# A change to a kernel

A Trainium2 kernel in Tile. Each change is traced through the code before it is run; then its result is given, and at the end why.

## The inputs

From the reference program:

~~~python
D_MODEL = 1024
BATCH = 1
SEQ = 1024
DEPTH = 1
DEC_BATCH = 8
DEC_SEQ = 4
PAST_LEN = 8192
PAGE_SIZE = 128
D_PLE = 256
MIX_A = 512
MIX_B = 512
N_HEADS_A = 4
HEAD_DIM_A = MIX_A // N_HEADS_A
CONV_W = 4
CHUNK_A = 64
S5_GROUP = 16
N_GROUPS_B = MIX_B // S5_GROUP
S5_STATE = 64
EPS = 1e-6
IN_COLS = 3 * MIX_A + 2 * N_HEADS_A + 2 * MIX_B
SPLIT_IDX = (MIX_A, 2 * MIX_A, 3 * MIX_A, 3 * MIX_A + N_HEADS_A,
             3 * MIX_A + 2 * N_HEADS_A, 3 * MIX_A + 2 * N_HEADS_A + MIX_B)
kernel_name = 'hymba_mlstm_s5_decode_step'
_first_inputs = setup_inputs
_narrow_inputs = setup_inputs
~~~

The reference program's inputs, by name, type and shape:

~~~text
x_prompt: float32 [1, 1024, 1024]
x_sample: float32 [8, 4, 1024]
p_prompt: float32 [1, 1, 1024, 256]
p_sample: float32 [1, 8, 4, 256]
state_mlstm_C: float32 [1, 8, 4, 128, 128]
state_mlstm_n: float32 [1, 8, 4, 128]
state_mlstm_m: float32 [1, 8, 4]
state_conv: float32 [1, 8, 3, 512]
state_s5_re: float32 [1, 8, 32, 64]
state_s5_im: float32 [1, 8, 32, 64]
ln_mix: float32 [1, 1024]
w_in: float32 [1, 1024, 2568]
b_igate: float32 [1, 4]
b_fgate: float32 [1, 4]
conv_w: float32 [1, 4, 512]
conv_b: float32 [1, 512]
w_q: float32 [1, 4, 128, 128]
w_k: float32 [1, 4, 128, 128]
w_v: float32 [1, 4, 128, 128]
ln_head: float32 [1, 512]
skip_a: float32 [1, 512]
s5_lam_re: float32 [1, 32, 64]
s5_lam_im: float32 [1, 32, 64]
s5_log_dt: float32 [1, 32, 64]
s5_B_re: float32 [1, 32, 64, 16]
s5_B_im: float32 [1, 32, 64, 16]
s5_C_re: float32 [1, 32, 16, 64]
s5_C_im: float32 [1, 32, 16, 64]
s5_D: float32 [1, 512]
w_glu: float32 [1, 512, 512]
b_glu: float32 [1, 512]
w_out: float32 [1, 1024, 1024]
w_ple: float32 [1, 256, 1024]
ln_ple: float32 [1, 1024]
w_ple_gate: float32 [1, 1024, 1024]
ln_final: float32 [1024]
~~~

## The kernel

This version passes the check below. Parts that the changes do not touch are left out, as marked.

~~~python
from contextlib import ExitStack
import concourse.bass as bass
import concourse.tile as tile
from concourse import mybir
from concourse.masks import make_identity
from concourse._compat import with_exitstack
F32 = mybir.dt.float32
F32R = mybir.dt.float32r
AF = mybir.ActivationFunctionType
ALU = mybir.AluOpType
MUL, ADD, SUB, MAX, MIN = ALU.mult, ALU.add, ALU.subtract, ALU.max, ALU.min
EPS = 1e-6
# ... lines 13 to 20 left out
CH = ((0, 384), (384, 384), (768, 288))
SLOT = 1056
@with_exitstack
def tile_hymba(ctx: ExitStack, tc: tile.TileContext, d: dict, o: list):
    nc = tc.nc
    (y_p, y_s, o_pC, o_pn, o_pm, o_pconv, o_pre, o_pim, o_sC, o_sn, o_sm, o_sconv, o_sre, o_sim) = o
    V, A, G, T = nc.vector, nc.scalar, nc.gpsimd, nc.tensor
    def dma(out, in_):
        nc.sync.dma_start(out, in_)
    def bcast(vec, n, parts=128):
        return bass.AP(tensor=vec.tensor, offset=vec.offset, ap=[[0, parts], [1, n]])
    const = ctx.enter_context(tc.tile_pool(name="const", bufs=1))
    dram = ctx.enter_context(tc.tile_pool(name="dram", bufs=1, space=bass.MemoryType.DRAM))
    ident = const.tile([128, 128], F32, name="ident")
    make_identity(nc, ident)
    mhalf = const.tile([128, 16], F32, name="mhalf")
    G.memset(mhalf, -0.5)
    ebase = const.tile([128, 32], F32, name="ebase")
    G.memset(ebase, E1)
    cols = const.tile([128, 112], F32, name="cols")
    def rsqrt(out, in_, scale, eps, tmp):
        n = in_.shape[-1]
        p = in_.shape[0]
        V.tensor_scalar(tmp, in_, scale, eps, op0=MUL, op1=ADD)
        G.tensor_tensor(out, tmp, mhalf[:p, :n], op=ALU.pow)
    ph1 = ExitStack()
    d_z = dram.tile([8, 128, 1056], F32, name="d_z")
    d_m = dram.tile([8, 128, 1056], F32, name="d_m")
    psum1 = ExitStack()
    psM = psum1.enter_context(tc.tile_pool(name="psM", bufs=3, space=bass.MemoryType.PSUM, reuse_waits="tile"))
    psT = psum1.enter_context(tc.tile_pool(name="psT", bufs=2, space=bass.MemoryType.PSUM, reuse_waits="tile"))
    psS = psum1.enter_context(tc.tile_pool(name="psS", bufs=3, space=bass.MemoryType.PSUM, reuse_waits="tile"))
    def pm(shape, name):
        return psM.tile(shape, F32, tag="mm", name=name)
    def pt(shape, name):
        return psT.tile(shape, F32, tag="tr", name=name)
# ... lines 57 to 64 stand in the diff
    def wtile(src, kk, n, name):
        raw = pw.tile([128, kk, n], F32, tag="wraw", name=f"raw_{name}", bufs=2)
        if isinstance(src, list):
            off = 0
            for s in src:
                w = s.shape[-1]
                dma(raw[:, :, off:off + w], s)
                off += w
        else:
            dma(raw, src)
        hi = pw.tile([128, kk, n], F32R, tag="whi", name=f"hi_{name}", bufs=3)
        lo = pw.tile([128, kk, n], F32R, tag="wlo", name=f"lo_{name}", bufs=3)
        with tc.high_priority():
            A.copy(hi, raw)
            G.tensor_tensor(lo, raw, hi.bitcast(F32), op=SUB)
        return hi, lo
    def mm3(ps, wh, wl, xh, xl, first, last):
        T.matmul(ps, wh, xh, start=first, stop=False)
        T.matmul(ps, wh, xl, start=False, stop=False)
        T.matmul(ps, wl, xh, start=False, stop=last)
    w_in = d["w_in"][0]
    def wcols(c0, n, k0=0, k1=8):
        return w_in[k0 * 128:k1 * 128, c0:c0 + n].rearrange("(k p) m -> p k m", p=128)
    xphase = ExitStack()
    xp = xphase.enter_context(tc.tile_pool(name="xp", bufs=1, side="right", reuse_waits="tile"))
    ln_row = xp.tile([128, 1024], F32, name="ln_row")
    dma(ln_row, bcast(d["ln_mix"], 1024))
    def x_src(i):
        if i < 8:
            return d["x_prompt"][0, i * 128:(i + 1) * 128, :]
        return d["x_sample"].rearrange("b t e -> (b t) e")
    def x_tile(i):
        n = 128 if i < 8 else 32
        xt = xp.tile([128, 1024], F32, tag="xt", name="xt", bufs=3)
        dma(xt[:n], x_src(i))
        xn = xp.tile([128, 1024], F32, tag="xn", name="xn", bufs=2)
# ... lines 101 to 107 left out
        for q in range(2):
# ... lines 109 to 112 left out
            A.copy(hi, tp[:, :, :n])
            V.tensor_tensor(aTl[c][:, 4 * q:4 * q + 4, off:off + n], tp[:, :, :n], hi.bitcast(F32), op=SUB)
    def mtile(hi, lo, evac, name):
        for c, (t0, n) in enumerate(CH):
# ... lines 117 to 119 left out
            with tc.high_priority():
# ... lines 121 to 142 left out
    skp = hcols[:, 4:8]
# ... lines 144 to 150 left out
    mlc1 = mlc
    gates = mlc.tile([128, 8, 9], F32, name="gates")
    G.memset(gates, 0.0)
# ... lines 154 to 157 left out
    def o_half(hh):
# ... lines 159 to 165 left out
        so[hh] = mlc1.tile([128, 8, 256], F32, tag="so", name=f"so{hh}", bufs=1)
        for i in range(9):
# ... lines 168 to 175 left out
            with tc.high_priority():
# ... lines 177 to 185 left out
    s5c = s5x.enter_context(tc.tile_pool(name="s5c", bufs=1, side="right", reuse_waits="tile"))
    s5t = ExitStack()
    s5p = s5t.enter_context(tc.tile_pool(name="s5p", bufs=1, side="right", reuse_waits="tile"))
    def st(n, name):
        return s5c.tile([128, n], F32, name=name)
# ... lines 191 to 193 left out
    G.tensor_tensor(dt, ebase[:, :16], cols[:, 32:48], op=ALU.pow)
    V.tensor_tensor(th, lr, dt, op=MUL)
    G.tensor_tensor(mag, ebase[:, :16], th, op=ALU.pow)
    V.tensor_tensor(th, li, dt, op=MUL)
    kq, rg, t1, t2 = st(16, "kq"), st(16, "rg"), st(16, "t1"), st(16, "t2")
    V.tensor_scalar(kq, th, INV2PI, MAGIC, op0=MUL, op1=ADD)
# ... lines 200 to 206 left out
    A.activation(t1, rg, AF.Sin, scale=0.5)
    V.tensor_tensor(t1, t1, t1, op=MUL)
    V.tensor_scalar(er, t1, -2.0, 1.0, op0=MUL, op1=ADD)
    def normal(r, i):
        V.tensor_tensor(t1, r, r, op=MUL)
        V.tensor_tensor(t2, i, i, op=MUL)
        V.tensor_tensor(t1, t1, t2, op=ADD)
        V.tensor_scalar(t1, t1, -0.5, 1.5, op0=MUL, op1=ADD)
        V.tensor_tensor(r, r, t1, op=MUL)
        V.tensor_tensor(i, i, t1, op=MUL)
    def square(dr, di, r, i):
        V.tensor_tensor(t1, r, r, op=MUL)
        V.tensor_tensor(t2, i, i, op=MUL)
        V.tensor_tensor(dr, t1, t2, op=SUB)
        V.scalar_tensor_tensor(di, r, 2.0, i, op0=MUL, op1=MUL)
# ... lines 222 to 230 left out
    V.tensor_tensor(rho, mag, mag, op=MUL)
    V.tensor_tensor(rho, rho, rho, op=MUL)
    V.tensor_tensor(rho, rho, rho, op=MUL)
# ... lines 234 to 240 left out
    pwr = s5c.tile([128, 16, 9], F32, name="pwr")
    pwi = s5c.tile([128, 16, 9], F32, name="pwi")
# ... lines 243 to 248 left out
    def bc(ap, n):
        return ap.unsqueeze(2).to_broadcast([128, ap.shape[1], n])
# ... lines 251 to 257 left out
    rAr, rAi = s5c.tile([128, 16, 8], F32, name="rAr"), s5c.tile([128, 16, 8], F32, name="rAi")
    rBr, rBi = s5c.tile([128, 16, 16], F32, name="rBr"), s5c.tile([128, 16, 16], F32, name="rBi")
# ... lines 260 to 272 left out
    V.tensor_tensor(den, lr, lr, op=MUL)
    V.tensor_tensor(t1, li, li, op=MUL)
    V.tensor_tensor(den, den, t1, op=ADD)
    V.reciprocal(den, den)
    V.tensor_tensor(t1, xr, lr, op=MUL)
    V.tensor_tensor(t2, ai, li, op=MUL)
    V.tensor_tensor(t1, t1, t2, op=ADD)
    V.tensor_tensor(gr, t1, den, op=MUL)
    V.tensor_tensor(t1, ai, lr, op=MUL)
    V.tensor_tensor(t2, xr, li, op=MUL)
    V.tensor_tensor(t1, t1, t2, op=SUB)
    V.tensor_tensor(gi, t1, den, op=MUL)
    Br = s5p.tile([128, 16, 16], F32, name="Br")
    Bi = s5p.tile([128, 16, 16], F32, name="Bi")
    for t_, s_ in ((Br, "s5_B_re"), (Bi, "s5_B_im")):
        dma(t_, d[s_][0].rearrange("(q g) p c -> (g p) q c", g=2))
    Bbr = s5c.tile([128, 16, 16], F32, name="Bbr")
    Bbi = s5c.tile([128, 16, 16], F32, name="Bbi")
# ... lines 291 to 293 left out
    Bs = s5c.tile([128, 33, 16], F32, name="Bs")
    V.memset(Bs[:, 32, :], 0.0)
    def stack(dst, re, im):
        for g2 in range(2):
            ph = slice(64 * g2, 64 * g2 + 64)
            A.copy(dst(slice(0, 64), g2), re[ph])
            A.copy(dst(slice(64, 128), g2), im[ph])
    stack(lambda ph, g2: Bs[ph, g2:32:2, :], Bbr, Bbi)
    Cr = s5c.tile([128, 16, 16], F32, name="Cr")
    Ci = s5c.tile([128, 16, 16], F32, name="Ci")
    for t_, s_ in ((Cr, "s5_C_re"), (Ci, "s5_C_im")):
        for half in range(2):
# ... lines 306 to 310 left out
            A.copy(t_[:, 8 * half:8 * half + 8, :], tp.rearrange("p (q c) -> p q c", c=16))
    x0r = s5c.tile([128, 8, 16], F32, name="x0r")
    x0i = s5c.tile([128, 8, 16], F32, name="x0i")
    for t_, s_ in ((x0r, "state_s5_re"), (x0i, "state_s5_im")):
        sn_ = s5p.tile([128, 128], F32, tag="cn", name="sn_", bufs=2)
        dma(sn_, d[s_][0].rearrange("b (q g) p -> (b q) (g p)", g=2))
        tp = pt([128, 128], "tpX")
        T.transpose(tp, sn_, ident)
        A.copy(t_.rearrange("p b q -> p (b q)"), tp)
    x0s = s5c.tile([128, 8, 32], F32, name="x0s")
    stack(lambda ph, g2: x0s[ph, :, g2:32:2], x0r, x0i)
    dsel = s5c.tile([128, 16], F32, name="dsel")
# ... lines 323 to 325 left out
    Dt = s5c.tile([128, 8], F32, name="Dt")
# ... lines 327 to 329 left out
    zt = s5p.tile([128, 512], F32, name="zt")
    V.memset(zt, 0.0)
    dK = dram.tile([16, 32, 256], F32, name="dK")
    dma(dK[:, :, 0:128], zt)
    s5t.close()
    s5 = s5x.enter_context(tc.tile_pool(name="s5", bufs=1, side="right", reuse_waits="tile"))
    d_us = [dram.tile([8, 16, 8, 144], F32, name=f"d_us{j}") for j in range(4)]
    d_y = [dram.tile([8, 16, 8, 136], F32, name=f"d_y{j}") for j in range(4)]
    fin = s5c.tile([128, 32], F32, name="fin")
    sfr = s5c.tile([128, 8, 16], F32, name="sfr")
    sfi = s5c.tile([128, 8, 16], F32, name="sfi")
    def s5_x(j):
        hi, lo = wtile(wcols(1544 + 128 * j, 128), 8, 128, f"xs{j}")
        xs = s5c.tile([128, 8, 144], F32, tag="xs", name="xs", bufs=2)
        V.memset(xs[:, 4:8, 0:8], 0.0)
        V.memset(xs[:, 0:4, 136:144], 0.0)
        def evac(c, t0, n, ps):
            n8 = min(n, 1024 - t0)
            A.copy(xs[:, :, 8 + t0 // 8:8 + (t0 + n8) // 8], ps[:, :n8].rearrange("p (k s) -> p s k", s=8))
# ... lines 349 to 355 left out
    def s5_mats(j):
        qs = slice(4 * j, 4 * j + 4)
        wtr = s5.tile([128, 4, 8, 16], F32, tag="wtr", name="wtr")
        wti = s5.tile([128, 4, 8, 16], F32, tag="wti", name="wti")
        u1 = s5.tile([128, 4, 9, 16], F32, tag="u1", name="u1")
        u2 = s5.tile([128, 4, 9, 16], F32, tag="u2", name="u2")
        def p4(ap, n):
            return ap.unsqueeze(3).to_broadcast([128, 4, n, 16])
        def b4(ap, n):
            return ap.unsqueeze(2).to_broadcast([128, 4, n, 16])
        a_r, a_i = p4(pwr[:, qs, 0:8], 8), p4(pwi[:, qs, 0:8], 8)
        cmul(V, wtr, wti, a_r, a_i, b4(Bbr[:, qs], 8), b4(Bbi[:, qs], 8), u1[:, :, :8], u2[:, :, :8])
        WV = []
        for t_, nm in ((wtr, "wvr"), (wti, "wvi")):
            tp = pt([128, 4, 128], "tpW")
            for q in range(4):
                T.transpose(tp[:, q, :], t_[:, q].rearrange("p s c -> p (s c)"), ident)
            w = s5.tile([128, 4, 128], F32, tag=nm, name=nm, bufs=2)
            A.copy(w, tp)
            WV.append(w)
        cs = s5.tile([128, 8, 9, 16], F32, tag="cs", name="cs", bufs=2)
        a_r, a_i = p4(pwr[:, qs], 9), p4(pwi[:, qs], 9)
        c_r, c_i = b4(Cr[:, qs], 9), b4(Ci[:, qs], 9)
        G.tensor_tensor(u1, a_r, c_r, op=MUL)
        G.tensor_tensor(u2, a_i, c_i, op=MUL)
        for g2 in range(2):
            ph = slice(64 * g2, 64 * g2 + 64)
            V.tensor_tensor(cs[0:64, g2:8:2], u1[ph], u2[ph], op=SUB)
        G.tensor_tensor(u1, a_r, c_i, op=MUL)
        G.tensor_tensor(u2, a_i, c_r, op=MUL)
        for g2 in range(2):
            ph = slice(64 * g2, 64 * g2 + 64)
            V.scalar_tensor_tensor(cs[64:128, g2:8:2], u1[ph], -1.0, u2[ph], op0=MUL, op1=SUB)
        kp = pv([128, 2, 128], "kp")
        for gg in range(2):
            for i in range(4):
                g = 4 * gg + i
                T.matmul(kp[32 * i:32 * i + 32, gg, :], Bs[:, 8 * j + g:8 * j + g + 2, :].rearrange("p q c -> p (q c)"),
                         cs[:, g, 0:8, :].rearrange("p t c -> p (t c)"), start=True, stop=True)
        ks = s5.tile([128, 2, 128], F32, tag="ks", name="ks")
        V.tensor_copy(ks, kp)
        for gg in range(2):
            V.scalar_tensor_tensor(ks[:, gg, 0:16], dsel, Dt[:, 2 * j + gg:2 * j + gg + 1], ks[:, gg, 0:16],
                                   op0=MUL, op1=ADD)
        for i in range(4):
            dma(dK[:, 8 * j + i:8 * j + 8:4, 128:256], ks[32 * i:32 * i + 16])
# ... lines 402 to 409 stand in the diff
            return ap.unsqueeze(2).to_broadcast([128, 4, 16, 8])
        def cb(ap):
            return ap.unsqueeze(3).to_broadcast([128, 4, 16, 8])
        cmul(G, rtr, rti, cb(rBr[:, qs]), cb(rBi[:, qs]), fb(rAr[:, qs]), fb(rAi[:, qs]), u3, u4)
        return WV, cs, tz, rtr, rti
    def s5_run(j, mats):
        WV, cs, tz, rtr, rti = mats
        us = s5.tile([128, 8, 144], F32, tag="us", name="us", bufs=1)
        dma(us, d_us[j].rearrange("s c g n -> (s c) g n"))
        y2 = s5.tile([128, 8, 136], F32, tag="y2", name="y2", bufs=1)
        for hh in range(2):
            q0 = 4 * j + 2 * hh
            vr, vi = pv([128, 2, 144], "vr"), pv([128, 2, 144], "vi")
            for v_, w in ((vr, WV[0]), (vi, WV[1])):
                for q in range(2):
                    for g2 in range(2):
                        ph = slice(64 * g2, 64 * g2 + 64)
                        T.matmul(v_[ph, q, :], w[:, 2 * hh + q, ph], us[:, 2 * (2 * hh + q) + g2, :],
                                 start=True, stop=True)
            Rr = rtr[:, 2 * hh:2 * hh + 2].rearrange("p q a b -> p q (a b)")
            Ri = rti[:, 2 * hh:2 * hh + 2].rearrange("p q a b -> p q (a b)")
            w = [s5.tile([128, 2, 128], F32, tag=f"w{i}", name=f"w{i}", bufs=1) for i in range(4)]
            V.tensor_tensor(w[0], vr[:, :, 8:136], Rr, op=MUL)
            V.tensor_tensor(w[1], vi[:, :, 8:136], Ri, op=MUL)
            V.tensor_tensor(w[2], vi[:, :, 8:136], Rr, op=MUL)
            V.tensor_tensor(w[3], vr[:, :, 8:136], Ri, op=MUL)
            A.copy(sfr[:, :, q0:q0 + 2], vr[:, :, 136:144].rearrange("p q b -> p b q"))
            A.copy(sfi[:, :, q0:q0 + 2], vi[:, :, 136:144].rearrange("p q b -> p b q"))
            V.tensor_tensor(w[0], w[0], w[1], op=ADD)
            V.tensor_tensor(w[2], w[2], w[3], op=SUB)
            zr = s5.tile([128, 2, 128], F32, tag="zr", name="zr")
            zi = s5.tile([128, 2, 128], F32, tag="zi", name="zi")
            for z_, w_ in ((zr, w[0]), (zi, w[2])):
                for q in range(2):
                    V.tensor_tensor_scan(z_[:, q, :], rho[:, q0 + q:q0 + q + 1].to_broadcast([128, 128]), w_[:, q, :],
                                         0.0, op0=MUL, op1=ADD)
            xs_ = s5.tile([128, 4, 137], F32, tag="xs_", name="xs_", bufs=2)
            G.memset(xs_[:, :, 8], 0.0)
            G.tensor_copy(xs_[:, :, 0:8], x0s[:, :, 2 * q0:2 * q0 + 4].rearrange("p b g -> p g b"))
            v = [s5.tile([128, 2, 128], F32, tag=f"w{i}", name=f"v{i}", bufs=1) for i in range(4)]
            V.tensor_tensor(v[0], zr, Rr, op=MUL)
            V.tensor_tensor(v[1], zi, Ri, op=MUL)
            G.tensor_tensor(v[2], zr, Ri, op=MUL)
            G.tensor_tensor(v[3], zi, Rr, op=MUL)
            for g2 in range(2):
                ph = slice(64 * g2, 64 * g2 + 64)
                V.tensor_tensor(xs_[0:64, g2:4:2, 9:137], v[0][ph], v[1][ph], op=SUB)
                V.tensor_tensor(xs_[64:128, g2:4:2, 9:137], v[2][ph], v[3][ph], op=ADD)
            A.copy(fin[:, 2 * q0:2 * q0 + 4], xs_[:, :, 136])
            for q in range(2):
                qi = 2 * hh + q
                ps = pv([128, 2, 136], "py")
                for g2 in range(2):
                    g = 2 * qi + g2
                    T.matmul(ps[:, g2, :], tz[:, g, :], us[:, g, 0:136], start=True, stop=False)
                    T.matmul(ps[:, g2, :], cs[:, g, 1:9, :].rearrange("p t c -> p (t c)"), xs_[:, 2 * q + g2, 0:136],
                             start=False, stop=True)
                sq = s5.tile([128, 2, 136], F32, tag="sq", name="sq", bufs=2)
                A.activation(sq, ps, AF.Square)
                V.scalar_tensor_tensor(sq, sq, 1.0 / GC, ps, op0=ADD, op1=MUL)
                A.activation(sq, sq, AF.Tanh, scale=GK * GC)
                V.scalar_tensor_tensor(y2[:, 2 * qi:2 * qi + 2, :], sq, 1.0, ps, op0=ADD, op1=MUL)
        for t in range(8):
            dma(d_y[j][:, :, t, :].rearrange("g c n -> c g n"), y2[16 * t:16 * t + 16])
    def s5_final():
        a4r = pwr[:, :, 4].unsqueeze(1).to_broadcast([128, 8, 16])
        a4i = pwi[:, :, 4].unsqueeze(1).to_broadcast([128, 8, 16])
        f1 = s5c.tile([128, 8, 16], F32, name="f1")
        f2 = s5c.tile([128, 8, 16], F32, name="f2")
        for t_, p_, q_, op in ((sfr, x0r, x0i, SUB), (sfi, x0i, x0r, ADD)):
            V.tensor_tensor(f1, a4r, p_, op=MUL)
            V.tensor_tensor(f2, a4i, q_, op=MUL)
            V.tensor_tensor(f1, f1, f2, op=op)
            V.tensor_tensor(t_, t_, f1, op=ADD)
# ... lines 484 to 490 stand in the diff
        T.transpose(tp, fin, ident)
        ob = s5c.tile([32, 128], F32, name="ob2")
        A.copy(ob, tp)
        dma(o_pre[0, 0], ob[:, 0:64])
        dma(o_pim[0, 0], ob[:, 64:128])
    for j in range(4):
        s5_x(j)
    for j in range(4):
        mats = s5_mats(j)
        s5_run(j, mats)
    s5_final()
    s5x.close()
    def z_tile(c0, idx, name):
        hi, lo = wtile(wcols(c0, 128), 8, 128, name)
        def evac(c, t0, n, ps):
            tz_ = pw.tile([128, 384], F32, tag="ztmp", name="ztmp", bufs=2)
            A.activation(tz_[:, :n], ps[:, :n], AF.Tanh, scale=0.5)
            V.scalar_tensor_tensor(tz_[:, :n], tz_[:, :n], 1.0, ps[:, :n], op0=ADD, op1=MUL)
            dma(d_z[idx, :, t0:t0 + n], tz_[:, :n])
        mtile(hi, lo, evac, name)
    o_half(0)
    colv = mlc.tile([128, 4, 32], F32, name="colv")
    scol = mlc.tile([32, 4, 4], F32, name="scol")
    senm = mlc.tile([128, 1], F32, name="senm")
    d_row = dram.tile([2, 4, 8, 128], F32, name="d_row")
    d_srow = dram.tile([3, 4, 32], F32, name="d_srow")
    cmask = mlc.tile([128, 128], F32, name="cmask")
    gx = ExitStack()
    gp_ = gx.enter_context(tc.tile_pool(name="gatep", bufs=1, reuse_waits="tile"))
    def gt_(shape, name):
        return gp_.tile(shape, F32, name=name)
    G.memset(cmask, 0.0)
    G.affine_select(out=cmask, in_=cmask, pattern=[[1, 128]], compare_op=ALU.is_ge, fill=NEG, base=0,
                    channel_multiplier=-1)
    fx = gates[:, 4:8, :]
    na, uu, zz, ww, pp = (gt_([128, 4, 9], n) for n in ("na", "uu", "zz", "ww", "pp"))
    V.scalar_tensor_tensor(na, fx, -1.0, fx, op0=MUL, op1=MIN)
    A.activation(uu, na, AF.Exp)
    V.tensor_scalar(zz, uu, 2.0, None, op0=ADD)
    V.reciprocal(zz, zz)
    V.tensor_tensor(zz, zz, uu, op=MUL)
    V.tensor_tensor(ww, zz, zz, op=MUL)
# ... lines 533 to 535 left out
    V.scalar_tensor_tensor(pp, pp, 1.0, zz, op0=ADD, op1=MUL)
    lf = gt_([128, 4, 9], "lf")
    V.tensor_scalar(lf, fx, 0.0, None, op0=MIN)
# ... lines 539 to 543 left out
    tp = pt([32, 2, 128], "tpr")
# ... lines 545 to 561 left out
    dma(o_pm[0, 0].unsqueeze(1), mc[:, 8:9])
    mp = gt_([32, 1], "mp")
    dma(mp, mc[:, 0:8])
    V.tensor_scalar(M_, M_, mp, None, op0=MAX)
    V.tensor_tensor(m_, M_, bb_, op=ADD)
    nM = gt_([32, 2, 128], "nM")
    V.tensor_scalar(nM[:, 0, :], M_, -1.0, None, op0=MUL)
    A.activation(nM[:, 1, :], M_, AF.Exp, scale=-1.0, bias=mp)
    dma(d_row.rearrange("x h c t -> (h c) x t"), nM)
# ... lines 571 to 573 left out
    A.activation(wl_, g_, AF.Exp, bias=nML)
    A.activation(en_, m_, AF.Exp, scale=-1.0)
    tp = pt([128, 3, 32], "tpk")
    for i, t_ in enumerate((g_, wl_, en_)):
        T.transpose(tp[:, i, :], t_, ident[:32, :32])
    V.tensor_copy(colv[:, 0:3], tp)
# ... lines 580 to 583 left out
    tp = pt([4, 2, 32], "tps")
    for i in range(2):
        T.transpose(tp[:, i, :], gs[:, i, :], ident[:32, :32])
    V.tensor_copy(sr, tp)
    rs1, rs2 = gt_([4, 8, 4], "rs1"), gt_([4, 8, 4], "rs2")
    V.memset(rs1, 1.0)
    V.memset(rs1[:, :, 0:1], 0.0)
    V.memset(rs2, 0.0)
    V.memset(rs2[:, :, 0:1], NEG)
    m0 = gt_([4, 8], "m0")
    dma(m0, d["state_mlstm_m"][0].rearrange("b h -> h b"))
    sb, sg, sM, sm_ = (gt_([4, 8, 4], n) for n in ("sb", "sg", "sM", "sm_"))
    def fl(ap):
        return ap.rearrange("p b t -> p (b t)")
    V.tensor_tensor_scan(fl(sb), fl(rs1), sr[:, 1, :], 0.0, op0=MUL, op1=ADD)
    V.tensor_tensor(fl(sg), sr[:, 0, :], fl(sb), op=SUB)
    V.tensor_tensor_scan(fl(sM), fl(rs2), fl(sg), NEG, op0=ADD, op1=MAX)
    m0b = m0.unsqueeze(2).to_broadcast([4, 8, 4])
    V.tensor_tensor(sM, sM, m0b, op=MAX)
    V.tensor_tensor(sm_, sM, sb, op=ADD)
    smo = gt_([4, 8], "smo")
    V.tensor_copy(smo, sm_[:, :, 3])
    dma(o_sm[0].rearrange("b h -> h b"), smo)
    srw = gt_([4, 3, 32], "srw")
    sx1, sx2, swl = gt_([4, 8, 4], "sx1"), gt_([4, 8, 4], "sx2"), gt_([4, 8, 4], "swl")
    V.tensor_scalar(srw[:, 0, :], fl(sM), -1.0, None, op0=MUL)
    V.tensor_tensor(sx1, m0b, sM, op=SUB)
    A.activation(srw[:, 1, :], fl(sx1), AF.Exp)
    A.activation(srw[:, 2, :], fl(sm_), AF.Exp, scale=-1.0)
    dma(d_srow.rearrange("x h t -> h x t"), srw)
    V.tensor_tensor(sx2, sg, sM[:, :, 3:4].to_broadcast([4, 8, 4]), op=SUB)
    A.activation(swl, sx2, AF.Exp)
    tp = pt([32, 2, 4], "tpq")
    T.transpose(tp[:, 0, :], fl(sg), ident[:4, :4])
    T.transpose(tp[:, 1, :], fl(swl), ident[:4, :4])
    V.tensor_copy(scol[:, 0:2, :], tp)
    dma(senm, d_srow[2].rearrange("h t -> (h t)").unsqueeze(1))
# ... lines 621 to 628 stand in the diff
        for k2 in range(2):
            wg.append(wtile([d["w_glu"][0][256 * k2:256 * k2 + 256, :].rearrange("(k p) m -> p k m", p=128)], 2, 512, f"wg{k2}"))
        for c, (t0, n) in enumerate(CG):
            k0 = 8 + t0 // 8
            last = n > 256
            yb = ml.tile([128, 4, 8, 32], F32, tag="yb", name="yb", bufs=1)
            if last:
                ysb = ml.tile([128, 4, 4, 8], F32, tag="ysb", name="ysb", bufs=1)
            for j in range(4):
                src = d_y[j].rearrange("g c t n -> (g c) t n")
                dma(yb[:, j, :, 0:32], src[:, :, k0:k0 + 32])
                if last:
                    dma(ysb[:, j], src[:, 0:4, 0:8])
            def views(j):
                out = [(0, 256, yb[:, j, :, 0:32].rearrange("p t n -> p n t"), 8)]
# ... lines 644 to 651 stand in the diff
                    A.activation(h_, v, AF.Copy, scale=0.5)
                    V.scalar_tensor_tensor(yl[:, j, off:off + m].rearrange("p (n t) -> p n t", t=t), v, 0.5,
                                           h_.bitcast(F32), op0=MUL, op1=SUB)
            for j in range(4):
                ps = pm([128, 288], "ps_g")
                for k in range(4):
                    hi, lo = wg[k // 2]
                    mm3(ps[:, :n], hi[:, k % 2, 128 * j:128 * j + 128], lo[:, k % 2, 128 * j:128 * j + 128],
                        yh[:, k, :n], yl[:, k, :n], k == 0, k == 3)
                zg = ml.tile([128, 288], F32, tag="zg", name="zg", bufs=2)
                dma(zg[:, :n], d_z[4 + j, :, t0:t0 + n])
                tg = ml.tile([128, 288], F32, tag="tg", name="tg", bufs=2)
                A.activation(tg[:, :n], ps[:, :n], AF.Tanh, scale=0.5, bias=bgl[:, j:j + 1])
                for off, m, v, t in views(j):
                    tv = tg[:, off:off + m].rearrange("p (n t) -> p n t", t=t)
                    V.scalar_tensor_tensor(tv, tv, 1.0, v, op0=ADD, op1=MUL)
                V.scalar_tensor_tensor(tg[:, :n], tg[:, :n], 0.125, zg[:, :n], op0=MUL, op1=MUL)
                dma(d_m[4 + j, :, t0:t0 + n], tg[:, :n])
    ml2 = ExitStack()
    mlc = ml2.enter_context(tc.tile_pool(name="mlc2", bufs=1, side="right", reuse_waits="tile"))
    wq = mlc.tile([128, 4, 128], F32, name="wq")
    wk = mlc.tile([128, 4, 128], F32, name="wk")
    wv = mlc.tile([128, 4, 128], F32, name="wv")
    for t_, nm in ((wq, "w_q"), (wk, "w_k"), (wv, "w_v")):
        dma(t_, d[nm][0].rearrange("h p e -> p h e"))
    SC = 128.0 ** -0.5
    Gm = mlc.tile([128, 4, 128], F32, name="Gm")
    scT = mlc.tile([128, 4, 24], F32, name="scT")
    gy = ExitStack()
    gq_ = gy.enter_context(tc.tile_pool(name="gq", bufs=1, side="right", reuse_waits="tile"))
    scr = gq_.tile([24, 512], F32, name="scr")
    dma(scr, d["state_conv"][0].rearrange("b j e -> (b j) e"))
    tp = pt([128, 4, 24], "tpv")
    for h in range(4):
        T.transpose(tp[:, h, :], scr[:, 128 * h:128 * h + 128], ident[:24, :24])
    V.tensor_copy(scT, tp)
    for h in range(4):
        tp = pt([128, 2, 128], "tpw")
        T.transpose(tp[:, 0, :], wq[:, h, :], ident)
        T.transpose(tp[:, 1, :], wk[:, h, :], ident)
        wT = gq_.tile([128, 2, 128], F32, tag="wT", name="wT", bufs=2)
        A.copy(wT, tp)
        gps = pv([128, 128], "gps")
        T.matmul(gps, wT[:, 0, :], wT[:, 1, :], start=True, stop=True)
        A.mul(Gm[:, h, :], gps, SC)
    gy.close()
    mx = ExitStack()
    ml = mx.enter_context(tc.tile_pool(name="ml", bufs=1, side="right", reuse_waits="tile"))
    xsm = mlc.tile([128, 4, 8, 7], F32, name="xsm")
    xcs = mlc.tile([128, 4, 32], F32, name="xcs")
    pcn = mlc.tile([128, 4, 27], F32, name="pcn")
# ... lines 703 to 709 stand in the diff
            A.copy(xm[:, 3 + t0:3 + t0 + n8], ps[:, :n8])
            if c == 2:
                V.tensor_copy(xsm[:, h, :, 3:7], ps[:, 256:288].rearrange("p (b t) -> p b t", t=4))
        V.tensor_copy(xsm[:, h, :, 0:3], scT[:, h, :].rearrange("p (b j) -> p b j", j=3))
        mtile(hi, lo, evac, "xm")
# ... lines 715 to 721 stand in the diff
        A.activation(tt_, xc, AF.Tanh)
        V.scalar_tensor_tensor(xc, tt_, 1.0, xc, op0=ADD, op1=MUL)
        a_ = ml.tile([128, 2, 8, 4], F32, tag="csm", name="csm", bufs=2)
        A.activation(a_[:, 0], xsm[:, h, :, 0:4], AF.Identity, bias=cvb[:, h:h + 1], scale=cvw[:, h:h + 1])
        for j in range(1, 4):
            V.scalar_tensor_tensor(a_[:, 0], xsm[:, h, :, j:j + 4], cvw[:, 4 * j + h:4 * j + h + 1], a_[:, 0],
                                   op0=MUL, op1=ADD)
        A.activation(a_[:, 1], a_[:, 0], AF.Tanh)
        V.scalar_tensor_tensor(xcs[:, h, :].rearrange("p (b t) -> p b t", t=4), a_[:, 1], 1.0, a_[:, 0],
# ... lines 731 to 788 stand in the diff
                        V.scalar_tensor_tensor(Cn, Cst, dcb[:, cc, 127:128], ups, op0=MUL, op1=ADD)
                    Cst = Cn
                s2 = slice(2 * c2, 2 * c2 + 2)
                V.tensor_copy(qn[:, s2], nps[:, :, 128])
# ... lines 793 to 809 stand in the diff
        A.mul(fo, fps, SC)
        dma(o_pC[0, 0, h], fo[:, 0:128])
        V.tensor_copy(pnc[:, h:h + 1], fo[:, 128:129])
    def lnorm(hs, qn, enm, p, n):
        w_ = [ml.tile([128, n], F32, tag=f"ln{i}", name=f"ln{i}", bufs=2) for i in range(5)]
        V.scalar_tensor_tensor(w_[0], qn, -1.0, qn, op0=MUL, op1=MAX)
        V.tensor_tensor(w_[0], w_[0], enm, op=MAX)
        V.reciprocal(w_[0], w_[0])
        st_ = ml.tile([128, n, 6], F32, tag="bst", name="bst", bufs=2)
        mv = ml.tile([128, n, 2], F32, tag="bmv", name="bmv", bufs=2)
        for c in range(n):
            V.bn_stats(st_[:, c, :], hs[:, c, :])
        for c in range(n):
            V.bn_aggr(mv[:, c, :], st_[:, c, :])
        V.scalar_tensor_tensor(w_[1], w_[0], 0.25, w_[0], op0=MUL, op1=MUL)
        V.tensor_tensor(w_[1], w_[1], mv[:, :, 1], op=MUL)
        rsqrt(w_[2], w_[1], 1.0, EPS, w_[3])
        V.scalar_tensor_tensor(w_[2], w_[0], 0.5, w_[2], op0=MUL, op1=MUL)
        V.scalar_tensor_tensor(w_[4], mv[:, :, 0], -1.0, w_[2], op0=MUL, op1=MUL)
        for c in range(n):
            A.activation(hs[:, c, :], hs[:, c, :], AF.Identity, bias=w_[4][:, c:c + 1], scale=w_[2][:, c:c + 1])
    bmask = mlc.tile([32, 8], F32, name="bmask")
    G.memset(bmask, 1.0)
    smask = mlc.tile([32, 4, 32], F32, name="smask")
    G.memset(smask, 0.0)
    for base_, pat, cm in ((0, [[-4, 8]], 1), (3, [[4, 8]], -1)):
        G.affine_select(out=bmask, in_=bmask, pattern=pat, compare_op=ALU.is_ge, fill=0.0, base=base_,
                        channel_multiplier=cm)
    for base_, pat, cm in ((0, [[0, 4], [-4, 8], [0, 4]], 1), (3, [[0, 4], [4, 8], [0, 4]], -1),
                           (0, [[0, 4], [4, 8], [1, 4]], -1)):
        v = smask.rearrange("p h (b t) -> p h b t", t=4)
        G.affine_select(out=v, in_=v, pattern=pat, compare_op=ALU.is_ge, fill=NEG, base=base_,
                        channel_multiplier=cm)
    smb = mlc.tile([32, 4, 32], F32, name="smb")
    dma(smb, d_srow[0].unsqueeze(0).to_broadcast([32, 4, 32]))
    sdc = mlc.tile([128, 4, 32], F32, name="sdc")
    dma(sdc, d_srow[1].unsqueeze(0).to_broadcast([128, 4, 32]))
    V.tensor_tensor(smb, smb, smask, op=ADD)
    V.tensor_tensor(smb, smb, scol[:, 0, :].unsqueeze(2).to_broadcast([32, 4, 32]), op=ADD)
    A.activation(smb, smb, AF.Exp)
    shs = mlc.tile([128, 1, 129], F32, name="shs")
    snc = mlc.tile([128, 8, 4], F32, name="snc")
    def sample_head(h):
# ... lines 853 to 855 left out
        qT = ml.tile([128, 32], F32, tag="sqT", name="sqT")
        kT = ml.tile([128, 32], F32, tag="skT", name="skT")
        A.copy(qT, qk[:, 0, :])
        A.mul(kT, qk[:, 1, :], SC)
        kv = pv([32, 2, 128], "skv")
        xv = ml.tile([128, 32], F32, tag="sxv", name="sxv")
# ... lines 862 to 864 left out
        kw = ml.tile([32, 128], F32, tag="skw", name="skw")
        V.tensor_scalar(kw, kv[:, 0, :], scol[:, 1, h:h + 1], SC, op0=MUL, op1=MUL)
        v1 = ml.tile([32, 129], F32, tag="sv1", name="sv1")
        V.memset(v1[:, 128:129], 1.0)
        A.copy(v1[:, 0:128], kv[:, 1, :])
        sps = pv([32, 32], "ssps")
        T.matmul(sps, kT, qT, start=True, stop=True)
        sd = ml.tile([32, 32], F32, tag="ssd", name="ssd")
        V.tensor_tensor(sd, smb[:, h, :], sps, op=MUL)
        qm = ml.tile([128, 8, 36], F32, tag="sqm", name="sqm")
# ... lines 875 to 877 left out
        c0 = ml.tile([128, 8, 129], F32, tag="sc0", name="sc0", bufs=1)
        dma(c0[:, :, 0:128], d["state_mlstm_C"][0, :, h].rearrange("b k v -> k b v"))
        V.tensor_copy(c0[:, :, 128], n0c.rearrange("p (b h) -> p h b", h=4)[:, h, :])
        nps = pv([32, 129], "snps")
        T.matmul(nps, sd, v1, start=True, stop=False)
        qf = qm.rearrange("p b x -> p (b x)")
        for b in range(8):
            T.matmul(nps, qf[:, 32 * b:32 * b + 32], c0[:, b, :], start=False, stop=b == 7)
        A.copy(shs[32 * h:32 * h + 32, 0, :], nps)
        dl = sdc[:, h, :].rearrange("p (b t) -> p b t", t=4)[:, :, 3:4]
        G.tensor_tensor(c0, c0, dl.to_broadcast([128, 8, 129]), op=MUL)
        for b0, nb in ((0, 3), (3, 3), (6, 2)):
            ups = pv([128, 3, 129], "sups")
            vm = ml.tile([32, 3, 129], F32, tag="svm", name="svm", bufs=2)
            G.tensor_tensor(vm[:, :nb], v1.unsqueeze(1).to_broadcast([32, nb, 129]),
                            bmask[:, b0:b0 + nb].unsqueeze(2).to_broadcast([32, nb, 129]), op=MUL)
            T.matmul(ups[:, :nb, :], kw, vm[:, :nb], start=True, stop=True)
            V.tensor_tensor(c0[:, b0:b0 + nb, :], c0[:, b0:b0 + nb, :], ups[:, :nb, :], op=ADD)
        dma(o_sC[0, :, h].rearrange("b k v -> k b v"), c0[:, :, 0:128])
        V.tensor_copy(snc[:, :, h], c0[:, :, 128])
    def sample_end():
        for t_, n, dst in ((snc.rearrange("p b h -> p (b h)"), 32, o_sn[0].rearrange("b h k -> (b h) k")),
                           (pnc, 4, o_pn[0, 0])):
            tp = pt([n, 128], "tpn")
            T.transpose(tp, t_, ident)
            ob = ml.tile([32, 128], F32, tag="sob", name="sob", bufs=1)
            A.copy(ob[:n], tp)
            dma(dst, ob[:n])
        tp = pt([27, 4, 128], "tpcv")
        for h in range(4):
            T.transpose(tp[:, h, :], pcn[:, h, :], ident)
        ob = ml.tile([27, 512], F32, tag="qd", name="cob", bufs=2)
        A.copy(ob, tp.rearrange("p h e -> p (h e)"))
        dma(o_sconv[0].rearrange("b j e -> (b j) e"), ob[0:24])
        dma(o_pconv[0, 0], ob[24:27])
        hs = shs[:, :, 0:128]
        V.scalar_tensor_tensor(hs[:, 0, :], sos, 1.0, hs[:, 0, :], op0=ADD, op1=MUL)
        lnorm(hs, shs[:, 0, 128:129], senm, 128, 1)
        tp = pt([128, 4, 32], "tpsh")
        T.transpose(tp.rearrange("p h t -> p (h t)"), hs[:, 0, :], ident)
        zt = ml.tile([128, 4, 32], F32, tag="szt", name="szt")
        dma(zt, d_z[0:4, :, 1024:1056].rearrange("h p t -> p h t"))
        sk = ml.tile([128, 4, 32], F32, tag="ssk", name="ssk")
        for h in range(4):
            G.tensor_scalar(sk[:, h, :], xcs[:, h, :], skp[:, h:h + 1], None, op0=MUL)
            V.scalar_tensor_tensor(sk[:, h, :], tp[:, h, :], lnh[:, h:h + 1], sk[:, h, :], op0=MUL, op1=ADD)
        G.tensor_tensor(sk, sk, zt, op=MUL)
        dma(d_m[0:4, :, 1024:1056].rearrange("h p t -> p h t"), sk)
    for h in range(4):
        if h == 2:
            o_half(1)
# ... lines 929 to 934 stand in the diff
    ml2.close()
    ph1.close()
    pA.close()
    psum1.close()
    ph2 = ctx.enter_context(ExitStack())
    pW = ph2.enter_context(tc.tile_pool(name="pW", bufs=1, reuse_waits="tile"))
    pH = ph2.enter_context(tc.tile_pool(name="pH", bufs=1, reuse_waits="tile"))
    ps2 = ph2.enter_context(tc.tile_pool(name="ps2", bufs=1, space=bass.MemoryType.PSUM, reuse_waits="tile"))
    d_h = dram.tile([1056, 1024], F32, name="d_h")
    def wload(src, k, nm):
        raw = pW.tile([128, 1024], F32, tag="Wraw", name="Wraw", bufs=2)
        dma(raw, src[128 * k:128 * k + 128, :])
        hi = pW.tile([128, 1024], F32R, tag="Whi", name=f"{nm}h{k}", bufs=8)
        lo = pW.tile([128, 1024], F32R, tag="Wlo", name=f"{nm}l{k}", bufs=8)
        A.copy(hi, raw)
        (V if k % 2 else G).tensor_tensor(lo, raw, hi.bitcast(F32), op=SUB)
        return hi, lo
    def rows_of(i):
        return 128 if i < 8 else 32
    hTh = [pH.tile([128, 8, rows_of(i)], F32R, name=f"hTh{i}") for i in range(9)]
    hTl = [pH.tile([128, 8, rows_of(i)], F32R, name=f"hTl{i}") for i in range(9)]
    a2 = ExitStack()
    pX = a2.enter_context(tc.tile_pool(name="pX", bufs=1, side="right", reuse_waits="tile"))
    Wo = [wload(d["w_out"][0], k, "wo") for k in range(8)]
    def out_tile(i):
        n = rows_of(i)
        t0 = 128 * i
        xt = pX.tile([128, 1024], F32, tag="xt2", name="xt2", bufs=2)
        dma(xt[:n], x_src(i))
        mh = pX.tile([128, 8, 128], F32R, tag="mh", name="mh", bufs=2)
        mlo = pX.tile([128, 8, 128], F32R, tag="mlo", name="mlo", bufs=2)
        mt = pX.tile([128, 8, 128], F32, tag="mt", name="mt", bufs=2)
        dma(mt[:, :, :n], d_m[:, :, t0:t0 + n].rearrange("k p t -> p k t"))
        A.copy(mh[:, :, :n], mt[:, :, :n])
        G.tensor_tensor(mlo[:, :, :n], mt[:, :, :n], mh[:, :, :n].bitcast(F32), op=SUB)
        for q in range(2):
            cs = slice(512 * q, 512 * q + 512)
# ... lines 972 to 979 left out
        for q in range(2):
# ... lines 981 to 984 left out
            A.copy(hi, tp[:, :, :n])
# ... lines 986 to 989 left out
    pG = ph2.enter_context(tc.tile_pool(name="pG", bufs=1, side="right", reuse_waits="tile"))
    Wg = [wload(d["w_ple_gate"][0], k, "wg") for k in range(8)]
    Wp = []
    for k in range(2):
# ... lines 994 to 997 left out
        A.copy(hi, raw)
        V.tensor_tensor(lo, raw, hi.bitcast(F32), op=SUB)
# ... lines 1000 to 1002 left out
    V.tensor_scalar(lnp, lnp, 0.5, None, op0=MUL)
    lnf = pG.tile([128, 1024], F32, name="lnf")
    dma(lnf, bcast(d["ln_final"], 1024))
    def gate_tile(i):
# ... lines 1007 to 1012 left out
        tp = ps2.tile([128, 2, 128], F32, tag="tr2", name="tr2", bufs=2)
# ... lines 1014 to 1017 left out
        A.copy(ph[:, :, :n], tp[:, :, :n])
# ... lines 1019 to 1023 left out
        for q in range(2):
            cs = slice(512 * q, 512 * q + 512)
# ... lines 1026 to 1035 left out
        for q in range(2):
            cs = slice(512 * q, 512 * q + 512)
            V.scalar_tensor_tensor(e_t[:n, cs], eps_[q][:n], sc[:n, 3:4], lnp[:n, cs], op0=MUL, op1=MUL)
        for q in range(2):
            cs = slice(512 * q, 512 * q + 512)
# ... lines 1041 to 1053 left out
        for q in range(2):
            cs = slice(512 * q, 512 * q + 512)
# ... lines 1056 to 1084 left out
~~~

## The check

Each version is built for the chip and then run in the instruction-level simulator with its race detector on. The run must end, and the outputs must be finite and agree with the reference within bounds. A version can fail by a data race, a semaphore race, a deadlock, NaN or inf, wrong values, a read of memory that it has not written, or a refusal by the build. The simulator fills memory that was never written with NaN and refuses most reads of bytes that still belong to an earlier tile. Tile gives a tile its slot at its first write; tiles of one tag take their slots in the order in which the code first writes them, while other ready work may be reordered; a deadlock over slots is found when the kernel is built. The race detector takes semaphore waits and drains, with what follows from them, as order. Queue order serves between TensorE's matmuls and transposes, except in the row-tile case below; on another engine it does not order a compute instruction's write after an earlier compute instruction's read, whatever the distance. It also counts as data races, when nothing orders them, two engines on one PSUM bank and 32-partition quadrant, reads included; two matmuls from different row tiles of one tiling mode into one bank and quadrant; and two Pool instructions in which different Q7 cores both read or both write the same 16 partitions, the cores being counted from each operand's start partition. A wait on an engine's compute instruction covers its earlier compute instructions. Most reads of SBUF or PSUM bytes last written under another tensor's name are refused, padding included.

## Change 1, to the kernel above

~~~diff
--- before.py
+++ after.py
@@ -57,8 +57,8 @@
     def pv(shape, name):
         return psS.tile(shape, F32, tag="sm", name=name)
     pA = ExitStack()
+    pa = pA.enter_context(tc.tile_pool(name="pa", bufs=1, reuse_waits="tile"))
     pw = pA.enter_context(tc.tile_pool(name="pw", bufs=1, reuse_waits="tile"))
-    pa = pA.enter_context(tc.tile_pool(name="pa", bufs=1, reuse_waits="tile"))
     mlc = pA.enter_context(tc.tile_pool(name="mlc", bufs=1, reuse_waits="tile"))
     aTh = [pa.tile([128, 8, n], F32R, name=f"aTh{c}") for c, (_, n) in enumerate(CH)]
     aTl = [pa.tile([128, 8, n], F32R, name=f"aTl{c}") for c, (_, n) in enumerate(CH)]
@@ -402,8 +402,8 @@
         tz = s5.tile([128, 8, 128], F32, tag="tz", name="tz", bufs=2)
         for s in range(8):
             dma(tz[16 * s:16 * s + 16], dK[:, 8 * j:8 * j + 8, 16 + 16 * s:144 + 16 * s])
-        rtr = s5.tile([128, 4, 16, 8], F32, tag="rtr", name="rtr", bufs=2)
-        rti = s5.tile([128, 4, 16, 8], F32, tag="rti", name="rti", bufs=2)
+        rtr = s5.tile([128, 4, 16, 8], F32, tag="rtr", name="rtr", bufs=1)
+        rti = s5.tile([128, 4, 16, 8], F32, tag="rti", name="rti", bufs=1)
         u3 = s5.tile([128, 4, 16, 8], F32, tag="u1", name="u3")
         u4 = s5.tile([128, 4, 16, 8], F32, tag="u2", name="u4")
         def fb(ap):
@@ -484,7 +484,7 @@
         for t_, dst in ((sfr, o_sre), (sfi, o_sim)):
             tp = pt([128, 128], "tpf")
             T.transpose(tp, t_.rearrange("p b q -> p (b q)"), ident)
-            ob = s5c.tile([128, 128], F32, tag="ob", name="ob", bufs=2)
+            ob = s5c.tile([128, 128], F32, tag="ob", name="ob", bufs=1)
             A.copy(ob, tp)
             dma(dst[0].rearrange("b (q g) p -> (b q) (g p)", g=2), ob)
         tp = pt([32, 128], "tpg")
@@ -621,8 +621,6 @@
     gx.close()
     for j in range(4):
         z_tile(2056 + 128 * j, 4 + j, f"zs{j}")
-    for j in range(4):
-        z_tile(512 + 128 * j, j, f"zm{j}")
     CG = ((0, 256), (256, 256), (512, 256), (768, 288))
     def glu():
         wg = []
@@ -644,8 +642,8 @@
                 if last:
                     out.append((256, 32, ysb[:, j].rearrange("p t b -> p b t"), 4))
                 return out
-            yh = ml.tile([128, 4, 288], F32R, tag="xm", name="yh", bufs=2)
-            yl = ml.tile([128, 4, 288], F32R, tag="xc", name="yl", bufs=2)
+            yh = ml.tile([128, 4, 288], F32R, tag="xc", name="yh", bufs=2)
+            yl = ml.tile([128, 4, 288], F32R, tag="ctmp", name="yl", bufs=1)
             for j in range(4):
                 for off, m, v, t in views(j):
                     h_ = yh[:, j, off:off + m].rearrange("p (n t) -> p n t", t=t)
@@ -703,7 +701,7 @@
     pnc = mlc.tile([128, 4], F32, name="pnc")
     def mtile_xm(h):
         hi, lo = wtile(wcols(128 * h, 128), 8, 128, f"xm{h}")
-        xm = ml.tile([128, 1027], F32, tag="xm", name="xm", bufs=2)
+        xm = mlc1.tile([128, 1027], F32, tag="xm", name="xm", bufs=2)
         V.memset(xm[:, 0:3], 0.0)
         def evac(c, t0, n, ps):
             n8 = min(n, 1024 - t0)
@@ -715,7 +713,7 @@
         V.tensor_copy(pcn[:, h, 0:24].rearrange("p (b j) -> p b j", j=3), xsm[:, h, :, 4:7])
         V.tensor_copy(pcn[:, h, 24:27], xm[:, 1024:1027])
         xc = ml.tile([128, 1024], F32, tag="xc", name="xc", bufs=2)
-        tt_ = ml.tile([128, 1024], F32, tag="xw", name="ctmp", bufs=1)
+        tt_ = ml.tile([128, 1024], F32, tag="ctmp", name="ctmp", bufs=1)
         A.activation(xc, xm[:, 0:1024], AF.Identity, bias=cvb[:, h:h + 1], scale=cvw[:, h:h + 1])
         for j in range(1, 4):
             V.scalar_tensor_tensor(xc, xm[:, j:j + 1024], cvw[:, 4 * j + h:4 * j + h + 1], xc, op0=MUL, op1=ADD)
@@ -731,58 +729,55 @@
                                op0=ADD, op1=MUL)
         return xm, xc
     def mlstm(h, xm, xc):
-        nmb = ml.tile([128, 8, 128], F32, tag="nmb", name="nmb")
-        dcb = ml.tile([128, 8, 128], F32, tag="dcb", name="dcb")
-        for t_, x in ((nmb, 0), (dcb, 1)):
-            dma(t_, d_row[x, h].unsqueeze(0).to_broadcast([128, 8, 128]))
-        G.tensor_tensor(nmb, nmb, cmask.unsqueeze(1).to_broadcast([128, 8, 128]), op=ADD)
-        qp = ml.tile([128, 1024], F32, tag="qp", name="qp")
+        Cst = None
         for t in range(2):
+            sl = slice(512 * t, 512 * t + 512)
+            gc = 8 * h + 4 * t
+            nmb = ml.tile([128, 4, 128], F32, tag="nmb", name="nmb", bufs=2)
+            dcb = ml.tile([128, 4, 128], F32, tag="dcb", name="dcb", bufs=2)
+            for t_, x in ((nmb, 0), (dcb, 1)):
+                dma(t_, d_row[x, h, 4 * t:4 * t + 4].unsqueeze(0).to_broadcast([128, 4, 128]))
+            G.tensor_tensor(nmb, nmb, cmask.unsqueeze(1).to_broadcast([128, 4, 128]), op=ADD)
+            qp = ml.tile([128, 512], F32, tag="qp", name="qp", bufs=2)
             ps = pv([128, 512], "qps")
-            T.matmul(ps, Gm[:, h, :], xc[:, 512 * t:512 * t + 512], start=True, stop=True)
-            A.copy(qp[:, 512 * t:512 * t + 512], ps)
-        v1 = ml.tile([128, 8, 129], F32, tag="v1", name="v1")
-        V.memset(v1[:, :, 128:129], 1.0)
-        xw = ml.tile([128, 8, 128], F32, tag="xw", name="xw")
-        for t in range(2):
+            T.matmul(ps, Gm[:, h, :], xc[:, sl], start=True, stop=True)
+            A.copy(qp, ps)
+            v1 = ml.tile([128, 4, 129], F32, tag="v1", name="v1", bufs=2)
+            V.memset(v1[:, :, 128:129], 1.0)
+            xw = ml.tile([128, 4, 128], F32, tag="xw", name="xw", bufs=2)
             ps = pv([128, 4, 128], "vps")
             for c in range(4):
                 cc = 4 * t + c
                 T.matmul(ps[:, c, :], xm[:, 3 + 128 * cc:131 + 128 * cc], wv[:, h, :], start=True, stop=True)
-            A.copy(v1[:, 4 * t:4 * t + 4, 0:128], ps)
+            A.copy(v1[:, :, 0:128], ps)
             tp = pt([128, 4, 128], "tpxc")
             for c in range(4):
                 cc = 4 * t + c
                 T.transpose(tp[:, c, :], xc[:, 128 * cc:128 * cc + 128], ident)
-            wcol = colv[:, 1, 8 * h + 4 * t:8 * h + 4 * t + 4]
-            V.tensor_tensor(xw[:, 4 * t:4 * t + 4, :], tp, wcol.unsqueeze(2).to_broadcast([128, 4, 128]), op=MUL)
-        Cst = None
-        for t in range(2):
-            sl = slice(4 * t, 4 * t + 4)
+            V.tensor_tensor(xw, tp, colv[:, 1, gc:gc + 4].unsqueeze(2).to_broadcast([128, 4, 128]), op=MUL)
             sp = pv([128, 4, 128], "sps")
             for c in range(4):
                 cc = 4 * t + c
-                T.matmul(sp[:, c, :], xc[:, 128 * cc:128 * cc + 128], qp[:, 128 * cc:128 * cc + 128],
+                T.matmul(sp[:, c, :], xc[:, 128 * cc:128 * cc + 128], qp[:, 128 * c:128 * c + 128],
                          start=True, stop=True)
             sd = ml.tile([128, 4, 128], F32, tag="sd", name="sd", bufs=2)
             for c in range(4):
-                cc = 4 * t + c
-                A.activation(sd[:, c, :], nmb[:, cc, :], AF.Exp, bias=colv[:, 0, 8 * h + cc:8 * h + cc + 1])
+                A.activation(sd[:, c, :], nmb[:, c, :], AF.Exp, bias=colv[:, 0, gc + c:gc + c + 1])
             V.tensor_tensor(sd, sd, sp, op=MUL)
             qd = ml.tile([128, 4, 128], F32, tag="qd", name="qd", bufs=2)
-            G.tensor_tensor(qd, qp[:, 512 * t:512 * t + 512].rearrange("p (c x) -> p c x", x=128), dcb[:, sl, :], op=MUL)
-            hs = ml.tile([128, 4, 128], F32, tag="hs", name="hs", bufs=1)
+            G.tensor_tensor(qd, qp.rearrange("p (c x) -> p c x", x=128), dcb, op=MUL)
+            hs = ml.tile([128, 4, 128], F32, tag="hs", name="hs", bufs=2)
             qn = ml.tile([128, 4], F32, tag="qn", name="qn", bufs=2)
             for c2 in range(2):
                 nps = pv([128, 2, 129], "nps")
                 for c in range(2):
-                    cc = 4 * t + 2 * c2 + c
-                    T.matmul(nps[:, c, :], sd[:, 2 * c2 + c, :], v1[:, cc, :], start=True, stop=Cst is None)
+                    cc = 2 * c2 + c
+                    T.matmul(nps[:, c, :], sd[:, cc, :], v1[:, cc, :], start=True, stop=Cst is None)
                     if Cst is not None:
-                        T.matmul(nps[:, c, :], qd[:, 2 * c2 + c, :], Cst, start=False, stop=True)
+                        T.matmul(nps[:, c, :], qd[:, cc, :], Cst, start=False, stop=True)
                     ups = pv([128, 129], "ups")
                     T.matmul(ups, xw[:, cc, :], v1[:, cc, :], start=True, stop=True)
-                    Cn = ml.tile([128, 129], F32, tag="Cst", name="Cst", bufs=2)
+                    Cn = ml.tile([128, 129], F32, tag="Cst", name="Cst", bufs=3)
                     if Cst is None:
                         V.tensor_copy(Cn, ups)
                     else:
@@ -793,17 +788,17 @@
                 V.scalar_tensor_tensor(hs[:, s2, :], so[h // 2][:, 4 * t + 2 * c2:4 * t + 2 * c2 + 2,
                                                                 128 * (h % 2):128 * (h % 2) + 128],
                                        1.0, nps[:, :, 0:128], op0=ADD, op1=MUL)
-            lnorm(hs, qn, colv[:, 2, 8 * h + 4 * t:8 * h + 4 * t + 4], 128, 4)
+            lnorm(hs, qn, colv[:, 2, gc:gc + 4], 128, 4)
             tp = pt([128, 4, 128], "tph")
             for c in range(4):
                 T.transpose(tp[:, c, :], hs[:, c, :], ident)
             sk = ml.tile([128, 512], F32, tag="sk", name="sk", bufs=1)
-            G.tensor_scalar(sk, xc[:, 512 * t:512 * t + 512], skp[:, h:h + 1], None, op0=MUL)
+            G.tensor_scalar(sk, xc[:, sl], skp[:, h:h + 1], None, op0=MUL)
             V.scalar_tensor_tensor(sk, tp.rearrange("p c x -> p (c x)"), lnh[:, h:h + 1], sk, op0=MUL, op1=ADD)
             zt = ml.tile([128, 512], F32, tag="zt", name="zt", bufs=1)
-            dma(zt, d_z[h, :, 512 * t:512 * t + 512])
+            dma(zt, d_z[h, :, sl])
             G.tensor_tensor(sk, sk, zt, op=MUL)
-            dma(d_m[h, :, 512 * t:512 * t + 512], sk)
+            dma(d_m[h, :, sl], sk)
         fps = pv([128, 129], "fps")
         T.matmul(fps, wk[:, h, :], Cst, start=True, stop=True)
         fo = ml.tile([128, 129], F32, tag="fo", name="fo", bufs=1)
@@ -929,6 +924,7 @@
         xm, xc = mtile_xm(h)
         mlstm(h, xm, xc)
         sample_head(h)
+        z_tile(512 + 128 * h, h, f"zm{h}")
     sample_end()
     glu()
     mx.close()
~~~

### Trace

1. The hunks in the diff's order.
 - Pools `pa` and `pw` are opened in swapped order, both on the left side.
 - `rtr`, `rti` ([128,4,16,8], 2048 B per partition) go from 2 slots to 1.
 - `ob` in `s5_final` (512 B) goes from 2 slots to 1.
 - The loop `for j in range(4): z_tile(512 + 128 * j, j, ...)` before `glu` is removed. It wrote `d_z[0..3]`.
 - In `glu`, `yh` moves from tag "xm" to "xc", and `yl` from "xc" to "ctmp" with 1 slot.
 - `xm` moves from `ml` to `mlc1`, 2 slots.
 - `tt_` moves from tag "xw" to "ctmp".
 - `mlstm` becomes a loop over two halves, with half-size `nmb`, `dcb`, `qp`, `v1`, `xw` at 2 slots each; `hs` gets 2 slots and `Cst` 3.
 - `lnorm`, `sk`, `zt` and the `d_m` store use `gc` and `sl`.
 - `z_tile(512 + 128 * h, h, f"zm{h}")` is added after `sample_head(h)`.

2. Pool order. Do tiles of `pa` or `pw` depend on which was opened first? Both names exist before `aTh`, `aTl` and before any call of `wtile`, and both are closed by `pA.close()`. Only base addresses change.

3. `rtr`/`rti` at one slot. The loop is `mats = s5_mats(j)` then `s5_run(j, mats)`. For j=0, `cmul(G, rtr, rti, ...)` writes and `s5_run(0)` reads `Rr`, `Ri` for hh=0 and 1. Only then is `s5_mats(1)`'s `rtr` written, and it waits for the release of the j=0 tile. No reader of j=0's tile comes later in the code than j=1's write, and the same holds at j=3. No cycle of slots.

4. `ob` at one slot. Trip 1 writes by `A.copy(ob, tp)` and reads by `dma(...)`; trip 2's copy waits for that DMA. `ob2` is under its own name. Closed by the DMA directly after the copy.

5. Half loop of `mlstm`, indices. For h=0, t=0: `sl`=0:512, `gc`=0, `dcb` holds chunks 0..3. For t=1: `sl`=512:1024, `gc`=4, `dcb` holds chunks 4..7. For h=3, t=1: `gc`=28, so `colv[:, 1, 28:32]` ends at 32, the tile's bound.
 - `qps` uses `xc[:, sl]`, and `qp` is then local. `sp` pairs `xc[:, 128*cc...]` (global) with `qp[:, 128*c...]` (local), the same chunk.
 - `vps` reads `xm[:, 3+128*cc : 131+128*cc]`; for cc=7 this is 899:1027, the width of `xm`.
 - In the inner loop `cc = 2 * c2 + c` runs 0..3 and indexes `sd`, `qd`, `v1`, `xw`, all half-size. The decay `dcb[:, cc, 127:128]` stands on an unchanged line and so takes the local `cc`, which matches the half-size `dcb`.
 - `V.tensor_copy(Cn, ups)` happens only at t=0, cc=0, since `Cst = None` is set once before the loop. The state is carried into t=1.

6. Slots there. Does any half keep a tile of a doubled tag alive beyond the next two writes? `nmb`, `dcb`, `qp`, `v1`, `xw`, `hs` are dead at the end of their trip. `Cst` needs the old one while the new one is written: two live, three slots. `fps` reads the last `Cst` before the next head writes one. No cycle.

7. PSUM. `pv([128,4,128])` is 2048 B, one bank; `nps` is 2·129·4 = 1032 B; `ups` is 516 B. psS has 3 slots, one bank each. In a c2 trip `nps` is held while `ups` tiles come and go: at most `nps` plus two. Each output piece opens with `start=True`. In `nps`, c=0's group is complete before c=1's begins: for Cst present, `start=False, stop=True` on `qd` comes before the next `start=True`. The Trainium skill's PSUM page says a `first_mm` clears bits over the bank, not data, so the finished c=0 sum stays.

8. Tags "xc" and "ctmp". `yh` is 4·288·4 = 4608 B in "xc", `yl` 4608 B in "ctmp". `glu()` comes after `sample_end()`, so `tt_` and `xc` have had their readers. For each chunk `yl` at one slot is written for j=0..3 and read by the `mm3` calls before the next chunk's `yl`. No slot cycle.

9. `xm` in `mlc1`. `xm` is 1027·4 = 4108 B, about 8.2 KB for two slots. `mlc1` is the first `mlc`, still open until `pA.close()`, and `mlc` is rebound to `mlc2` only later, so the name reaches the left pool. Against it, `ml` loses two slots of "xm" (9216 B with `yh`) and gains 4608 B of "ctmp", 2048 B of `hs` and one `Cst`. In the S5 phase 4096 B of `rtr`/`rti` and 512 B of `ob` go. The full total of either phase depends on left-out allocations and cannot be formed. The net growth is several KB at most, and nothing printed shows an overflow.

10. The moved `z_tile`. Who writes `d_z[h]` before its first read? `z_tile` stores by `dma(d_z[idx, :, t0:t0 + n], tz_[:, :n])`. The writes left in front of the head loop are `z_tile(2056 + 128 * j, 4 + j, ...)`, that is `d_z[4..7]`. The head loop now runs `mtile_xm(h)`, `mlstm(h, xm, xc)`, `sample_head(h)`, then `z_tile(512 + 128 * h, h, ...)`.
 - Inside `mlstm(h)`: `dma(zt, d_z[h, :, sl])`.
 - h=0, t=0: reads `d_z[0, :, 0:512]`. No earlier line writes index 0; the first write follows in the code, after `sample_head(0)`.
 - h=1: reads `d_z[1]`, while only `d_z[0]` and `d_z[4..7]` have been written. h=3: `d_z[3]` likewise.

11. Could the scheduler bring the write in front? Dependencies are tracked from the order in which accesses are written, so the later store to `d_z[0]` is a write after a read and is made to wait for the `zt` load. The reordering freedom cannot turn the pair around, and the high-priority copies in `wtile` do not touch `d_z`. The load therefore meets unwritten bytes on every schedule.

12. Could another store cover those bytes? The `d_m` stores go to another DRAM tile, and no printed code stores to `d_z` except through `z_tile`. Lines 731 onward of the head code appear in the diff around `zt` and show none. `sample_end` reads `d_z[0:4, :, 1024:1056]` after all four `z_tile` calls, so that read is covered; only the `mlstm` reads are not.

13. Consequence. The load of `zt` meets the unwritten fill (NaN); `G.tensor_tensor(sk, sk, zt, op=MUL)` and `dma(d_m[h, :, sl], sk)` depend on that load. The NaN is a consequence; the fault is the read of never-written DRAM.

14. Weighing. The regrouped `mlstm`, the tags and the slots hold. Space is an open but small doubt, which would fail at build. The certain fault is `dma(zt, d_z[h, :, sl])` at h=0, ahead of its only writer. The forecast is a failure by reading memory never written, with NaN on the way as the nearest alternative label.

Verdict before the run: it reads memory that it has not written, or goes out of bounds (chance of passing: 2 in 100).

### Result

The version produced NaN or inf.

~~~text
NonfiniteError: d_z_70 has 65536 nan elements, 100%
~~~

## Trying a fix

Step 10 found this fault. The message's `d_z_70` is `d_z`, and its 65536 NaN elements, 100%, match the 128 by 512 load of `zt`. Each head's `z_tile` must stand before its `mlstm`; keeping it inside the loop preserves the interleaving.

~~~diff
--- before.py
+++ after.py
@@ -923,7 +923,7 @@
             o_half(1)
         xm, xc = mtile_xm(h)
+        z_tile(512 + 128 * h, h, f"zm{h}")
         mlstm(h, xm, xc)
         sample_head(h)
-        z_tile(512 + 128 * h, h, f"zm{h}")
     sample_end()
     glu()
~~~

The three `dma` stores of `z_tile` cover columns 0 to 1056 of `d_z[h]` and now precede both `zt` loads, which wait for them. `sample_end` still comes later. No tile or pool is added, so the space total stays. `xm` and `xc` merely live across one weight tile, in tags that `z_tile` does not use. The remaining risk is a second fault in the half loop that the NaN hid. Chance of passing: 90 in 100.

The patched version passed the check.

The run confirms that with `z_tile` called between `mtile_xm(h)` and `mlstm(h, xm, xc)` the version passes; it was not run on a chip. The patch cures the fault: each `zt` load now waits for the stores of its own head's `z_tile` to its columns. It gives up only the place of `z_tile` after `sample_head(h)`. The other reader, `sample_end`, was already covered. No run tested the other hunks alone.

## Why change 1 failed

A load depends only on stores that stand before it in the code, since Tile tracks accesses in that order; a store written later is held behind the load. This follows from that tracking together with the check's statement on unwritten memory. Before the change the loop with `z_tile(512 + 128 * j, j, f"zm{j}")`, ahead of all heads, protected the loads.

A chip would be harmed: the load would fetch whatever HBM held, and the product goes into `d_m[h]`. Not run.

The trace in hindsight. The cause was reached exactly. Step 10 decided it, by setting the load in `mlstm` against the first store to `d_z[h]`; step 11 closed the escape through reordering, and step 12 the escape through another store. Step 14 put the label the wrong way round in "a failure by reading memory never written, with NaN on the way as the nearest alternative label": the result is labelled NaN or inf. Step 13 is right that the NaN follows from the missing write, but the message stops at the source of the load and names neither `sk` nor `d_m`. Step 9 formed no space total because allocations are left out; since this version reached simulation, its space and its slot order passed the build. That the patched version passed supports the regrouped `mlstm`, the moved tags and the smaller slot counts, which it shares, though only together.

To carry over. When a change moves the writes of a DRAM scratch tensor, find the first load of each part of it and check that the stores to those bytes stand before it in code order, in every trip of a loop; Tile orders the accesses as written and cannot supply a missing earlier write.
